# A change to a kernel

A Trainium2 kernel in Tile. Each change is traced through the code before it is run; then its result is given, and at the end why.

## The inputs

From the reference program:

~~~python
D_MODEL = 1024
BATCH = 1
SEQ = 128
DEPTH = 2
DEC_BATCH = 1
DEC_SEQ = 512
PAST_LEN = 128
GRID_W = 64
N_AH_LAYERS = (DEPTH + 1) // 2
N_ML_LAYERS = DEPTH // 2
A_HEADS = 4
A_KV_HEADS = 2
A_GROUP = A_HEADS // A_KV_HEADS
A_HEAD_DIM = 128
A_Q = A_HEADS * A_HEAD_DIM
A_KV = A_KV_HEADS * A_HEAD_DIM
Q_BLOCK = 128
ROPE_THETA = 10000.0
HY_CH = D_MODEL // 2
HY_BANDS = 8
HY_EMB = 1 + 2 * HY_BANDS
HY_W = 64
HY_TARGET = 1e-2
HY_FAST_PCT = 0.3
HY_SLOW_PCT = 1.5
HY_MAX_DECAY = math.log(HY_TARGET) / HY_FAST_PCT
HY_MIN_DECAY = math.log(HY_TARGET) / HY_SLOW_PCT
AH_IN = A_Q + 2 * A_KV + 3 * HY_CH
AH_OUT = A_Q + HY_CH
ML_HEADS = 8
ML_HEAD_DIM = D_MODEL // ML_HEADS
ML_W = ML_HEADS * ML_HEAD_DIM
ML_IN = 4 * ML_W + 4 * ML_HEADS
ML_CHUNK = 64
D_FF = 2816
NORM_EPS = 1e-6
NEG_BIG = -1e30
kernel_name = 'hybrid_diffusion_step'
~~~

The reference program's inputs, by name, type and shape:

~~~text
x_prompt: float32 [1, 128, 1024]
x_sample: float32 [1, 512, 1024]
cache_attn_k: float32 [1, 1, 128, 2, 128]
cache_attn_v: float32 [1, 1, 128, 2, 128]
state_mlstm_C: float32 [1, 1, 2, 8, 128, 128]
state_mlstm_n: float32 [1, 1, 2, 8, 128]
state_mlstm_m: float32 [1, 1, 2, 8]
c: float32 [1, 1024]
c_ctx: float32 [1024]
w_mod: float32 [2, 1024, 6144]
b_mod: float32 [2, 6144]
norm_mix_pre: float32 [2, 1024]
norm_mix_post: float32 [2, 1024]
norm_ffn_pre: float32 [2, 1024]
norm_ffn_post: float32 [2, 1024]
ffn_w_up: float32 [2, 1024, 5632]
ffn_conv_w: float32 [2, 3, 5632]
ffn_conv_b: float32 [2, 5632]
ffn_w_down: float32 [2, 2816, 1024]
ah_w_in: float32 [1, 1024, 2560]
ah_w_out: float32 [1, 1024, 1024]
attn_q_norm: float32 [1, 128]
attn_k_norm: float32 [1, 128]
hy_conv_w: float32 [1, 3, 1536]
hy_conv_b: float32 [1, 1536]
hy_w1: float32 [1, 17, 64]
hy_b1: float32 [1, 64]
hy_w2: float32 [1, 64, 64]
hy_b2: float32 [1, 64]
hy_w3: float32 [1, 64, 1024]
hy_b3: float32 [1, 1024]
hy_sin_freq: float32 [1, 2, 64]
hy_skip: float32 [1, 512]
ml_w_in: float32 [1, 1024, 4128]
ml_b_gates: float32 [1, 32]
ml_conv_w: float32 [1, 3, 2048]
ml_conv_b: float32 [1, 2048]
ml_head_norm: float32 [1, 1024]
ml_w_out: float32 [1, 1024, 1024]
~~~

## The kernel

This version passes the check below. Parts that the changes do not touch are left out, as marked.

~~~python
import math
from contextlib import ExitStack
import numpy as np
import concourse.bass as bass
import concourse.tile as tile
from concourse import mybir
from concourse._compat import with_exitstack
F32 = mybir.dt.float32
FR = mybir.dt.float32r
I32 = mybir.dt.int32
AF = mybir.ActivationFunctionType
ALU = mybir.AluOpType
AX = mybir.AxisListType
P = 128
D = 1024
KT = D // P
LS, LP = 512, 128
T = LS + LP
NTT = T // P
# ... lines 20 to 45 left out
NV = _n
# ... lines 47 to 91 stand in the diff
                self.advance()
# ... lines 93 to 105 stand in the diff
    rp = ctx.enter_context(tc.tile_pool(name="rp", bufs=11))
    pp = ctx.enter_context(tc.tile_pool(name="pp", bufs=45))
# ... lines 108 to 114 stand in the diff
            nc.sync.dma_start(t, src)
# ... lines 116 to 118 left out
    def row(name, dt=F32):
        return rp.tile([P, D], dt, tag="row", name=name)
# ... lines 121 to 145 stand in the diff
    nc.vector.memset(ones, 1.0)
# ... lines 147 to 163 left out
    def mm3(out, lhs, rhs, first=True, last=True):
        for q, (a, b) in enumerate(SPLIT3):
            MM(out, lhs[a], rhs[b], first and q == 0, last and q == 2)
    PARTS = ((0, CUT, P), (CUT, T, 512))
# ... lines 168 to 173 stand in the diff
                yield
    def fm_task(src, act, name, evac, needs=()):
        def run(w):
            od.need(needs)
            od.take("mm")
            ps = mm(name)
# ... lines 180 to 186 stand in the diff
        def early(n):
            def run(w):
                od.need(needs_a)
                od.take("mm")
                st[n] = (mm(specs[n][1]), w)
                yield from fm_part(st[n][0], w, act, 0)
            return Task(run, specs[n][0], hold=True)
        def late(n):
            def run(_):
                od.need(needs_b)
# ... lines 197 to 203 stand in the diff
    def tm_tasks(lhs, src, nk, tiles, name, finish, prep=None, needs=lambda k: ()):
        pss = {}
        def make(k):
            def run(w):
                od.need(needs(k))
                for i in tiles:
                    if k == 0:
# ... lines 211 to 216 stand in the diff
                            MM(pss[i][:, s], a[x], w[y][:, s], k == 0 and q == 0, k == nk - 1 and q == 2)
                    if k == nk - 1:
                        finish(pss[i], i)
                    yield
            return Task(run, src(k), prep=None if prep is None else (lambda: prep(k)))
# ... lines 222 to 239 left out
    def mod_gate(l, s, r):
        for g in range(2):
            t = row(f"gw{l}{s}{g}")
            for n in range(2):
                c = slice(n * 512, n * 512 + 512)
                yield "aux"
# ... lines 246 to 253 stand in the diff
        if s in (2, 5):
# ... lines 255 to 268 stand in the diff
            MM(pt[:, 2 * k : 2 * k + 2], r[0:5, k * P : (k + 1) * P], V("comb", 0, 2, 0, 5))
        m = const([P, KT, 2], f"mod_{l}{s}")
        pt3 = pt[:, 0:16].rearrange("p (k s) -> p k s", s=2)
        if s in (1, 4):
            g = V(("g_mix" if s == 1 else "g_ffn") + str(l), 0, 8).unsqueeze(2)
# ... lines 274 to 280 stand in the diff
        st = {}
        def make(n, k):
            def run(w):
# ... lines 284 to 289 stand in the diff
                           k == 0 and j == 0 and q == 0, k == 3 and j == 1 and q == 1)
                if k == 3:
                    if n == 0:
# ... lines 293 to 299 stand in the diff
            src = A["w_mod"][l, k * 256 : (k + 1) * 256, s * D + n * 512 : s * D + n * 512 + 512]
            return Task(run, src.rearrange("(j p) c -> p j c", p=P))
# ... lines 302 to 316 stand in the diff
            yield "aux"
            ps = aux(f"{name}t{b}")
            for q in range(4):
                k = 4 * b + q
                TR(ps[:, q * P : (q + 1) * P], sq[:, k * P : (k + 1) * P])
            sh, gs = mods[l, s], mods[l, s + 1]
            for q in range(4):
                k = 4 * b + q
                t = ps[:, q * P : (q + 1) * P]
                nc.vector.tensor_scalar(t, t, gs[:, k, g : g + 1], sh[:, k, g : g + 1], op0=ALU.mult, op1=ALU.add)
# ... lines 327 to 334 stand in the diff
        t = row(name + "t")
        ss = small(name + "ss", 1)
        nc.scalar.activation(t, ps, AF.Square, accum_out=ss)
# ... lines 338 to 353 stand in the diff
# ... lines 354 to 359 left out
        nc.vector.tensor_scalar(x, ps, V(bname, 0, 1, 0, HW), V(fname, 0, 1, 0, HW), op0=ALU.add, op1=ALU.mult)
# ... lines 361 to 372 left out
    def forward(ft, src_c, src_s, cols, C, S, name):
        n = cols.stop - cols.start
        for comp, src, dst in ((0, src_c, C), (1, src_s, S)):
# ... lines 376 to 385 left out
            if comp == 0:
# ... lines 387 to 394 stand in the diff
        for n, (fn, bn) in enumerate((("hf0", "hb1"), ("hf1", "hb2"))):
            yield "mm"
            ps = mm(f"hyp{n}")
# ... lines 398 to 408 stand in the diff
        for b in range(5):
# ... lines 410 to 417 left out
# ... lines 418 to 430 stand in the diff
            yield from forward(ft, hs, hd, c, gc, gs, f"g{ft}")
            G.append((gc, gs))
        gp = row("gp")
        yield "mm"
        ps = mm("gpp")
# ... lines 436 to 442 stand in the diff
    def gated_value(i, z1, zv):
        vx[i] = page(f"vx{i}")
        nc.vector.tensor_tensor(vx[i][:, 0:T], z1[:, 0:T], zv[:, 0:T], op=ALU.mult)
# ... lines 446 to 459 stand in the diff
# ... lines 460 to 463 left out
    def inverse(i, ab, yp):
        ch = slice(i * P, (i + 1) * P)
        cl = (i % 2) * P
        ps = mm(f"iy{i}")
# ... lines 468 to 476 left out
        nc.vector.scalar_tensor_tensor(ys, ys, V("hskip", i), ps[:, 0:LS].rearrange("p (a t) -> p t a", a=2),
# ... lines 478 to 484 stand in the diff
        G, gp = hy["G"], hy["gp"]
        yield "mm"
        ps = mm("vpp")
        for q in range(2):
# ... lines 489 to 502 stand in the diff
            ab = [page(f"ab{hf}{q}")[:, 0:512] for q in range(4)]
            for ft in range(2):
# ... lines 505 to 518 left out
# ... lines 519 to 537 stand in the diff
    def attn_setup():
        at["rope"] = page("rope")[:, 0:512].rearrange("p (i a b) -> p i a b", i=4, a=2)
        nc.sync.dma_start(at["rope"], A["rope"])
        at["qkg"] = row("qkg")[:, 0:768].rearrange("p (a b) -> p a b", a=6)
# ... lines 542 to 551 left out
    def qkv_evac(ps, i):
        nc.scalar.copy(at["v"][i], ps[:, 768:1024])
        six = lambda x: x.rearrange("p (a b) -> p a b", a=6)
        sq = row(f"qsq{i}")
        n3 = six(sq[:, 0:768])
        nc.scalar.activation(sq[:, 0:768], ps[:, 0:768], AF.Square)
# ... lines 558 to 560 left out
# ... lines 561 to 573 stand in the diff
# ... lines 574 to 579 left out
# ... lines 580 to 589 stand in the diff
            pt = aux(f"qkt{i}{g}")
            for a in range(3):
                TR(pt[:, a * P : (a + 1) * P], o3[:, 3 * g + a, :])
            for a in range(3):
# ... lines 594 to 601 stand in the diff
        h, nm = 2 * kv + a, f"{2 * kv + a}{i}"
        tk = slice(i * P, (i + 1) * P)
        nk = 5 if i < 4 else 1
        ps = mm(f"s{nm}")
        q = [x[:, tk] for x in at["qT"][h]]
        if i < 4:
            mm3(ps[:, 0:512], q, [x[:, 0:LS] for x in at["kT"][kv]])
            mm3(ps[:, 512:640], q, [x[:, kv, :] for x in at["kc"]])
        else:
            mm3(ps[:, 0:P], q, [x[:, LS:T] for x in at["kT"][kv]])
        s = ps[:, 0 : nk * P]
        mx, su, rr = small(f"mx{nm}", 1), small(f"su{nm}", 1), small(f"rr{nm}", 1)
        nc.vector.tensor_reduce(mx, s, axis=AX.X, op=ALU.max)
# ... lines 615 to 628 stand in the diff
            pt = mm(f"pt{kv}{i}{a}")
            for b in range(nk):
# ... lines 631 to 637 stand in the diff
            h, tk = 2 * kv + a, slice(i * P, (i + 1) * P)
            po = aux(f"po{kv}{i}{a}")
            for b in range(nk):
                v = at["v"][(b if b < 4 else 5) if i < 4 else 4]
                MM(po[:, 0:P], v[:, kv * P : (kv + 1) * P], pth[u][:, b * P : (b + 1) * P], b == 0, b == nk - 1)
            del pth[u]
# ... lines 644 to 671 stand in the diff
# ... lines 672 to 678 left out
    def act_keys(tag, l, tiles):
        return [(tag, l, i) for i in tiles]
    def up_specs(l, act, hid):
        specs = []
        st = {}
        def gate(j):
            def f(ps):
                g = conv(ps, f"fw{l}", f"fb{l}", j, 2 * NJ, f"zg{l}{j}")
                nc.scalar.activation(g[:, 0:T], g[:, 0:T], AF.Gelu)
                st[j] = g
            return f
        def value(j):
            def f(ps):
                v = conv(ps, f"fw{l}", f"fb{l}", NJ + j, 2 * NJ, f"zu{l}{j}")
                hid[j] = page(f"hid{l}{j}")
                nc.gpsimd.tensor_tensor(hid[j][:, 0:T], st.pop(j)[:, 0:T], v[:, 0:T], op=ALU.mult)
# ... lines 695 to 730 left out
        def __init__(self, name):
            self.name, self.t = name, None
# ... lines 733 to 742 left out
    def gates(pg):
# ... lines 744 to 750 stand in the diff
# ... lines 751 to 757 left out
# ... lines 758 to 764 stand in the diff
            nc.vector.tensor_tensor_scan(d(b_[rows]), d(cm[rows]), d(lf[rows]), 0.0, ALU.mult, ALU.add)
            nc.vector.tensor_tensor_scan(d(m_[rows, 0:LS]), d(lf[rows, 0:LS]), d(gi[rows, 0:LS]),
# ... lines 767 to 773 stand in the diff
# ... lines 774 to 779 left out
# ... lines 780 to 786 stand in the diff
        nc.scalar.activation(ws, ws, AF.Exp)
# ... lines 788 to 794 stand in the diff
# ... lines 795 to 797 left out
        sel = cst.tile([104, R], FR, tag="sel", name="sel")
        nc.scalar.copy(sel, V("idst", 0, 40, 0, 104))
        wsd = page("wsd")[:R, 0:80].rearrange("p (d h c) -> p d h c", d=2, h=8)
# ... lines 801 to 807 stand in the diff
            ps = aux(f"colp{cc[0]}")
            for c in cc:
                for q, src in enumerate((aa, wi, em, wt)):
                    o = (c - cc[0]) * 160 + q * R
# ... lines 812 to 825 stand in the diff
    hp = {}
    def head_specs(h):
        def silu2(m, key, name):
            def f(ps):
                z = conv(ps, "mw", "mb", m, 16, "z" + name)
                th = page("t" + name)
                nc.scalar.activation(th[:, 0:T], z[:, 0:T], AF.Tanh, scale=0.5)
                nc.vector.scalar_tensor_tensor(z[:, 0:T], th[:, 0:T], 1.0, z[:, 0:T], op0=ALU.add, op1=ALU.mult)
                hp[h, key] = z
# ... lines 835 to 839 left out
        def ogate(ps):
# ... lines 841 to 847 stand in the diff
                (A["w_ml"][24 + h], f"mo{h}", ogate)]
    def head_mix(h):
# ... lines 850 to 853 left out
        ps = mm(f"vT{h}")
        for c in range(5):
# ... lines 856 to 864 stand in the diff
            TR(ps[:, c * P : (c + 1) * P], k[:, c * P : (c + 1) * P])
        kw = []
        for d in range(2):
            t = page(f"kw{h}{d}")
# ... lines 869 to 876 stand in the diff
            s = slice(c * P, (c + 1) * P)
# ... lines 878 to 885 stand in the diff
            yield "mm"
            mb = mm(f"mb{h}{d}")
            lhs = bc(sel[:, g : g + 1], [104, P])
            MM(mb[:, 0:LS], lhs, mhl[:, 0:LS])
            MM(mb[:, LS:T], lhs, mhl[:, LS:T])
            w = page(f"w{h}{d}")
            for c in range(5):
# ... lines 893 to 903 stand in the diff
            seq = list(range(4)) if d == 0 else [3, 2, 1, 0]
            cb = page(f"cb{nm}")[:, 0:516].rearrange("p (c e) -> p c e", c=4)
            nc.sync.dma_start(cb[:, seq[0], :], A["C0"][d, h])
            yield "aux"
            pd = aux(f"dl{nm}")
            for n in range(3):
                c = seq[n]
                MM(pd[:, n * 129 : n * 129 + 129], kw[d][:, c * P : (c + 1) * P], v1[:, c, :])
            for n in range(3):
# ... lines 913 to 919 stand in the diff
            MM(pc[:, P : P + 1], kw[d][:, LS:T], v1[:, 4, P : P + 1])
            co = page(f"co{nm}")
# ... lines 922 to 929 stand in the diff
            t4 = ps.rearrange("p (c e) -> p c e", c=4)
            for c in range(4):
# ... lines 932 to 939 stand in the diff
            for c in range(4):
                MM(i4[:, c, 0:129], w[:, c * P : (c + 1) * P], v1[:, c, :])
            yield "aux"
            pin = aux(f"pi{nm}")
# ... lines 944 to 951 stand in the diff
            nc.vector.tensor_tensor(dn, dn, col[:, :, 2, g], op=ALU.max)
            nc.vector.reciprocal(dn, dn)
            if d == 0:
                nc.vector.tensor_tensor(c5(hs[:, 0:T]), nu[:, :, 0:P], bc(dn.unsqueeze(2), [P, 5, P]), op=ALU.mult)
# ... lines 956 to 962 stand in the diff
        for c in range(5):
# ... lines 964 to 979 stand in the diff
    tasks = []
    act0 = Lazy("a0")
    tasks += mod_tasks(0, 0) + mod_tasks(0, 1)
    zz = {}
    def u_spec(m):
        def f(ps):
            z = conv(ps, "hw", "hb", m, 12, f"zh{m}")
            zz[m] = z
# ... lines 988 to 994 stand in the diff
    def hyena_rest():
        yield [("vt", i) for i in range(4)]
        yield from long_conv()
# ... lines 998 to 1002 left out
    for half in ((0, 1), (2, 3), (4,)):
        qs.append(tm_tasks(lambda k, i: [x[:, i * P : (i + 1) * P] for x in act0[k]],
                           lambda k: A["w_in0"][k * P : (k + 1) * P, 0:D], KT, half, f"qkv{half[0]}",
                           lambda ps, i: od.spawn(qkv_evac(ps, i))))
    def begin_attn(_):
        od.need([("mix", i) for i in range(4, 8)])
# ... lines 1009 to 1015 stand in the diff
    tasks += [Task(spawn_attn)] + md[12:]
    xs = [None] * NTT
# ... lines 1018 to 1047 left out
    def issue(n):
        while state["dma"] < min(n, len(wt_tasks)):
            t = wt_tasks[state["dma"]]
            t.raw = wp.tile([P, 1024], F32, tag="raw", name=f"wr{state['dma']}")
            three = len(t.src.shape) == 3
            nc.sync.dma_start(t.raw.rearrange("p (j c) -> p j c", j=2) if three else t.raw, t.src)
            state["dma"] += 1
# ... lines 1055 to 1077 left out
    nc.sync.dma_start(hy["w3"][: HW + 1, :], A["hy_w3"])
# ... lines 1079 to 1098 stand in the diff
        prefetch()
        for _ in t.run(t.w):
            od.pump()
        if t.src is not None and not t.hold:
# ... lines 1103 to 1143 left out
    row = np.repeat(np.arange(LS // 64), 64).astype(np.float32)
# ... lines 1145 to 1253 left out
~~~

## The check

Each version is built for the chip and then run in the instruction-level simulator with its race detector on. The run must end, and the outputs must be finite and agree with the reference within bounds. A version can fail by a data race, a semaphore race, a deadlock, NaN or inf, wrong values, a read of memory that it has not written, or a refusal by the build. The simulator fills memory that was never written with NaN and refuses most reads of bytes that still belong to an earlier tile. Tile gives a tile its slot at its first write; tiles of one tag take their slots in the order in which the code first writes them, while other ready work may be reordered; a deadlock over slots is found when the kernel is built.

## Change 1, to the kernel above

~~~diff
--- before.py
+++ after.py
@@ -47,45 +47,99 @@
 def bc(ap, shape):
     return ap.broadcast_to(list(shape))
 class Order:
+    LAT = 60.0
     def __init__(self):
-        self.clock = 0.0
+        self.t = dict.fromkeys(("PE", "DVE", "ACT", "POOL", "SP"), 0.0)
+        self.wrote = {}
+        self.last = {}
         self.sides = []
         self.ready = set()
         self.cap = {"mm": 3, "aux": 2}
-        self.side_cap = dict(self.cap)
-        self.live = {"mm": 0, "aux": 0}
-    def spawn(self, gen, delay=0.0):
-        self.sides.append([self.clock + delay, gen, ()])
-    def free(self, s):
-        if isinstance(s[2], str):
-            return self.live[s[2]] < self.side_cap[s[2]]
-        return all(k in self.ready for k in s[2])
-    def take(self, kind):
-        while self.live[kind] >= self.cap[kind]:
-            self.advance()
+        self.slots = {k: [0.0] * n for k, n in self.cap.items()}
+        self.fin = 0.0
+    @property
+    def clock(self):
+        return self.t["PE"]
+    @staticmethod
+    def blocks(ap):
+        d = ap.ap
+        pitch = d[0][0] or 1
+        lo = hi = ap.offset % pitch if pitch > 1 else 0
+        for st, n in d[1:]:
+            if st > 0:
+                hi += st * (n - 1)
+            else:
+                lo += st * (n - 1)
+        return ap.name, range(lo // P, hi // P + 1)
+    def avail(self, aps):
+        t = 0.0
+        for ap in aps:
+            nm, bl = self.blocks(ap)
+            w = self.wrote.get(nm)
+            if w:
+                t = max([t] + [w[q] for q in bl if q in w])
+        return t
+    def issue(self, eng, cost, outs, ins, lat=0.0):
+        t = max(self.t[eng], self.avail(ins) + self.LAT)
+        for o in outs:
+            t = max(t, self.last.get(o.name, (0.0, ""))[0] if self.last.get(o.name, (0.0, ""))[1] != eng else 0.0)
+        e = t + cost
+        self.t[eng] = e
+        f = e + lat
+        for o in outs:
+            nm, bl = self.blocks(o)
+            w = self.wrote.setdefault(nm, {})
+            for q in bl:
+                w[q] = f
+        for o in list(outs) + list(ins):
+            x = self.last.get(o.name)
+            if x is None or x[0] < f:
+                self.last[o.name] = (f, eng)
+        self.fin = max(self.fin, f)
+    def spawn(self, gen, after=()):
+        self.sides.append([max(self.clock, self.avail(after)), gen, ()])
+    def when(self, s):
+        r = s[2]
+        if isinstance(r, str):
+            return max(s[0], min(self.slots[r])) if self.slots[r] else None
+        return s[0] if all(k in self.ready for k in r) else None
     def step(self, s):
+        keep, self.fin = self.fin, 0.0
         s[2] = ()
         try:
             d = next(s[1])
         except StopIteration:
             self.sides = [x for x in self.sides if x is not s]
+            self.fin = keep
             return
+        s[0] = max(self.fin, s[0])
         if isinstance(d, (list, str)):
             s[2] = d
-        else:
-            s[0] = self.clock + (d or 0.0)
+        elif d is not None:
+            s[0] = self.clock + d
+        self.fin = keep
     def pump(self):
         while True:
-            due = [s for s in self.sides if s[0] <= self.clock and self.free(s)]
-            if not due:
+            for s in self.sides:
+                w = self.when(s)
+                if w is not None and w <= self.clock:
+                    self.step(s)
+                    break
+            else:
                 return
-            self.step(due[0])
+    def first(self):
+        return min(((w, n) for n, w in enumerate(map(self.when, self.sides)) if w is not None), default=(None, 0))
     def advance(self):
-        ok = [x for x in self.sides if self.free(x)]
-        assert ok, (self.live, [(x[1].__name__, x[2]) for x in self.sides])
-        s = min(ok, key=lambda x: x[0])
-        self.clock = max(self.clock, s[0])
-        self.step(s)
+        w, n = self.first()
+        assert w is not None, [(x[1].__name__, x[2]) for x in self.sides]
+        self.step(self.sides[n])
+    def until(self, t):
+        self.pump()
+        while True:
+            w, n = self.first()
+            if w is None or w >= max(t, self.clock):
+                return
+            self.step(self.sides[n])
     def need(self, keys):
         for k in keys:
             while k not in self.ready:
@@ -93,13 +147,74 @@
     def drain(self):
         while self.sides:
             self.advance()
+    def take(self, kind):
+        while not self.slots[kind]:
+            self.advance()
+        self.until(min(self.slots[kind]))
+    def got(self, kind, ap):
+        assert self.slots[kind], ap.name
+        t = min(self.slots[kind])
+        self.slots[kind].remove(t)
+        self.last[ap.name] = (t, "")
+    def gave(self, kind, ap):
+        self.slots[kind].append(self.last[ap.name][0])
+class Lane:
+    def __init__(self, od, engine, key):
+        self.od, self.engine, self.key = od, engine, key
+    def cost(self, op, outs, ins):
+        n = 1
+        for d in max(outs + ins, key=lambda a: a.free_size()).shape[1:]:
+            n *= d
+        psum = any(str(a.space) == bass.MemoryType.PSUM for a in outs + ins)
+        if self.key == "DVE":
+            if op in ("tensor_scalar", "tensor_copy") and not psum:
+                return 0.52 * n + 70 + (60 if len(ins) > 1 else 0)
+            return 1.04 * n + (130 if psum else 70)
+        if self.key == "ACT":
+            return 0.833 * n + 95 + (145 if len(ins) > 1 else 0)
+        if op == "tensor_tensor":
+            return 2.3 * n + 25
+        return 1.05 * n + 25
+    def __getattr__(self, op):
+        f = getattr(self.engine, op)
+        def call(*args, **kw):
+            r = f(*args, **kw)
+            isap = lambda a: hasattr(a, "free_size")
+            aps = [a for a in args if isap(a)]
+            ins = aps[1:] + [a for k, a in kw.items() if isap(a) and k != "accum_out"]
+            outs = aps[:1] + [a for k, a in kw.items() if k == "accum_out"]
+            if op == "dma_start":
+                t = self.od.t
+                n = outs[0].nbytes()
+                self.od.issue("SP", 70.0, [], [])
+                self.od.dma = max(getattr(self.od, "dma", 0.0), self.od.t["SP"], self.od.avail(ins)) + n / 400.0
+                f_ = self.od.dma + 2000.0
+                for o in outs:
+                    nm, bl = self.od.blocks(o)
+                    w = self.od.wrote.setdefault(nm, {})
+                    for q in bl:
+                        w[q] = f_
+                self.od.fin = max(self.od.fin, f_)
+                return r
+            self.od.issue(self.key, self.cost(op, outs, ins), outs, ins)
+            LOG.append((r.ins.name, self.key, self.od.t[self.key]))
+            return r
+        self.__dict__[op] = call
+        return call
+LOG = []
 class Task:
     def __init__(self, run, src=None, prep=None, hold=False):
         self.run, self.src, self.prep, self.hold = run, src, prep, hold
         self.w = None
+class Bunch:
+    def __init__(self, nc, od):
+        self.tensor = nc.tensor
+        self.vector, self.scalar = Lane(od, nc.vector, "DVE"), Lane(od, nc.scalar, "ACT")
+        self.gpsimd, self.sync = Lane(od, nc.gpsimd, "POOL"), Lane(od, nc.sync, "SP")
 @with_exitstack
 def hybrid_step(ctx: ExitStack, tc: tile.TileContext, A: dict, O: dict):
-    nc = tc.nc
+    od = Order()
+    nc = Bunch(tc.nc, od)
     ctx.enter_context(tc.manual_schedule())
     cst = ctx.enter_context(tc.tile_pool(name="cst", bufs=1))
     wp = ctx.enter_context(tc.tile_pool(name="wp", bufs=3))
@@ -108,7 +223,6 @@
     sp = ctx.enter_context(tc.tile_pool(name="sp", bufs=24))
     mmp = ctx.enter_context(tc.tile_pool(name="mmp", bufs=3, space=bass.MemoryType.PSUM))
     auxp = ctx.enter_context(tc.tile_pool(name="auxp", bufs=2, space=bass.MemoryType.PSUM))
-    od = Order()
     def const(shape, name, src=None, dt=F32):
         t = cst.tile(shape, dt, tag=name, name=name)
         if src is not None:
@@ -121,25 +235,26 @@
     def small(name, n=64, dt=F32):
         return sp.tile([P, 64], dt, tag="sm", name=name)[:, :n]
     def mm(name):
-        assert od.live["mm"] < 3, name
-        od.live["mm"] += 1
-        return mmp.tile([P, 1024], F32, tag="mm", name=name)
+        t = mmp.tile([P, 1024], F32, tag="mm", name=name)
+        od.got("mm", t)
+        return t
     def aux(name):
-        assert od.live["aux"] < 2, name
-        od.live["aux"] += 1
-        return auxp.tile([P, 512], F32, tag="aux", name=name)
-    def done(kind):
-        od.live[kind] -= 1
+        t = auxp.tile([P, 512], F32, tag="aux", name=name)
+        od.got("aux", t)
+        return t
     def MM(out, lhsT, rhs, start=True, stop=True):
-        nc.tensor.matmul(out, lhsT, rhs, start=start, stop=stop)
+        r = nc.tensor.matmul(out, lhsT, rhs, start=start, stop=stop)
         n = 1
         for d in rhs.shape[1:]:
             n *= d
         t = max(107.0, n / 2.4 + 2.5)
-        od.clock += t if rhs.dtype == FR else max(214.0, 4 * n / 2.4 + 5.0)
+        t = t if rhs.dtype == FR else max(214.0, 4 * n / 2.4 + 5.0)
+        od.issue("PE", t, [out], [lhsT, rhs], 100.0)
+        LOG.append((r.ins.name, "PE", od.t["PE"]))
     def TR(out, in_, idn=None):
-        nc.tensor.transpose(out, in_, ident if idn is None else idn)
-        od.clock += 107.0
+        r = nc.tensor.transpose(out, in_, ident if idn is None else idn)
+        od.issue("PE", 107.0, [out], [in_], 100.0)
+        LOG.append((r.ins.name, "PE", od.t["PE"]))
     vec = const([P, NV], "vec", A["vec"])
     ident = const([P, P], "ident", A["ident"])
     ones = const([P, P], "ones")
@@ -168,6 +283,8 @@
     def fm_part(ps, w, act, part):
         c0, c1, o = PARTS[part]
         for k in range(KT):
+            if k % 2 == 0:
+                od.until(od.avail([x[:, k * P : (k + 2) * P] for x in w] + [x[:, c0:c1] for x in act[k] + act[k + 1]]))
             mm3(ps[:, o : o + c1 - c0], [x[:, k * P : (k + 1) * P] for x in w],
                 [x[:, c0:c1] for x in act[k]], k == 0, k == KT - 1)
             if k % 2:
@@ -180,7 +297,7 @@
             yield from fm_part(ps, w, act, 0)
             yield from fm_part(ps, w, act, 1)
             evac(ps[:, P : P + T])
-            done("mm")
+            od.gave("mm", ps)
         return Task(run, src)
     def fm_head(specs, act, needs_a, needs_b):
         st = [None] * len(specs)
@@ -197,7 +314,7 @@
                 ps, w = st[n]
                 yield from fm_part(ps, w, act, 1)
                 specs[n][2](ps[:, P : P + T])
-                done("mm")
+                od.gave("mm", ps)
                 release()
             return Task(run)
         return [early(n) for n in range(len(specs))] + [late(n) for n in range(len(specs))]
@@ -211,6 +328,7 @@
                         od.take("mm")
                         pss[i] = mm(f"{name}_{i}")
                     a = lhs(k, i)
+                    od.until(od.avail(list(w) + list(a)))
                     for q, (x, y) in enumerate(SPLIT3):
                         for n in range(2):
                             s = slice(n * 512, n * 512 + 512)
@@ -246,8 +364,8 @@
                 pb = aux(f"modb{l}{s}{g}{n}")
                 MM(pb, bc(V("comb", g, 1, 0, 5), [5, P]), r[0:5, c])
                 nc.scalar.copy(t[:, c], pb)
-                done("aux")
-                yield 900
+                od.gave("aux", pb)
+                yield
             mods[l, s, g] = t
         od.ready.add(("mod", l, s))
     def mod_finish(l, s, r, later):
@@ -255,14 +373,14 @@
             post = row(f"modn{l}{s}")
             nc.sync.dma_start(post[0:5, :], A["post_mix" if s == 2 else "post_ffn"][l])
             nc.vector.tensor_tensor(r[0:5, :], r[0:5, :], post[0:5, :], op=ALU.mult)
-            yield 3000
+            yield
             if later:
                 mods[l, s] = r
                 od.ready.add(("modr", l, s))
             else:
                 yield from mod_gate(l, s, r)
             return
-        yield 2500
+        yield
         yield "aux"
         pt = aux(f"modt{l}{s}")
         for k in range(KT):
@@ -274,7 +392,7 @@
             nc.vector.scalar_tensor_tensor(m, pt3, 1.0, bc(g, [P, KT, 2]), op0=ALU.add, op1=ALU.mult)
         else:
             nc.vector.tensor_copy(m, pt3)
-        done("aux")
+        od.gave("aux", pt)
         mods[l, s] = m
         od.ready.add(("mod", l, s))
     def mod_tasks(l, s, later=False):
@@ -284,6 +402,7 @@
                 if k == 0:
                     od.take("aux")
                     st["acc"] = aux(f"mod{l}{s}{n}")
+                od.until(od.avail(w))
                 for j in range(2):
                     for q in range(2):
                         MM(st["acc"][0:4, :], cs[:, 2 * k + j, :], w[q][:, j * 512 : j * 512 + 512],
@@ -293,7 +412,7 @@
                         st["r"] = row(f"modr{l}{s}")
                         nc.sync.dma_start(st["r"][4:5, :], A["b_mod"][l : l + 1, s * D : (s + 1) * D])
                     nc.scalar.copy(st["r"][0:4, n * 512 : n * 512 + 512], st["acc"][0:4, :])
-                    done("aux")
+                    od.gave("aux", st["acc"])
                     if n == 1:
                         od.spawn(mod_finish(l, s, st["r"], later))
                 yield
@@ -302,15 +421,17 @@
         return [make(n, k) for n in range(2) for k in range(4)]
     def new_act(name):
         return [(page(f"{name}h{k}", FR), page(f"{name}l{k}", FR)) for k in range(KT)]
-    def pre_norm(x, i, l, s, act, name, key):
+    def pre_norm(x, i, l, s, act, name, key, junk=None):
         g = 0 if i < 4 else 1
-        sq = row(name + "sq")
+        sq = row(name + "sq") if junk is None else junk
         ss = small(name + "ss", 1)
         nc.scalar.activation(sq, x, AF.Square, accum_out=ss)
-        yield 1200
+        yield
         r = rsqrt(ss, 1, 1.0 / D, name)
+        if junk is not None:
+            sq = x
         nc.scalar.mul(sq, x, r)
-        yield 2300
+        yield
         yield [("mod", l, s), ("mod", l, s + 1)]
         tk = slice(i * P, (i + 1) * P)
         for b in range(2):
@@ -327,8 +448,8 @@
             for q in range(4):
                 k = 4 * b + q
                 split(act[k][0][:, tk], act[k][1][:, tk], ps[:, q * P : (q + 1) * P])
-            done("aux")
-            yield 300
+            od.gave("aux", ps)
+            yield
         od.ready.add(key)
     def boundary(ps, i, l, s, xs, nxt, name, key):
         g = 0 if i < 4 else 1
@@ -338,16 +459,16 @@
         if xs[i] is None:
             xs[i] = row(f"x{i}")
             nc.sync.dma_start(xs[i], A["x"][i * P : (i + 1) * P, :])
-        yield 1200
+        yield
         r = rsqrt(ss, 1, 1.0 / D, name)
         yield [("mod", l, s)]
         nc.vector.scalar_tensor_tensor(t, ps, r, mods[l, s, g], op0=ALU.mult, op1=ALU.mult)
-        done("mm")
+        od.gave("mm", ps)
         nc.vector.tensor_tensor(xs[i], xs[i], t, op=ALU.add)
         if nxt is None:
             nc.sync.dma_start(O["y"][i * P : (i + 1) * P, :], xs[i])
             return
-        yield 3300
+        yield
         yield from pre_norm(xs[i], i, l + (s == 5), 3 if s == 2 else 0, nxt, name + "n", key)
     pi2 = 2.0 * math.pi
     C1 = 6.28125
@@ -387,8 +508,8 @@
                 nc.vector.tensor_tensor(dst[:, n : 2 * n], ps[:, 0:n], t, op=ALU.subtract)
             else:
                 nc.vector.scalar_tensor_tensor(dst[:, n : 2 * n], ps[:, 0:n], -1.0, t, op0=ALU.mult, op1=ALU.add)
-            done("mm")
-            yield 1000
+            od.gave("mm", ps)
+            yield
     def filters():
         z, w, w3 = hy["z"], hy["w"], hy["w3"]
         src, wt = z[:HE], w[:HE, 0:HW]
@@ -398,11 +519,11 @@
             MM(ps[:HW, 0:512], wt, src[:, 0:512])
             MM(ps[:HW, 512:T], wt, src[:, 512:T])
             x = sin_arg(ps[:HW, 0:T], fn, bn, f"hys{n}")
-            done("mm")
+            od.gave("mm", ps)
             h = page(f"hyh{n}")
             nc.scalar.activation(h[:HW, :T], x, AF.Sin)
             src, wt = h[:HW], w[:HW, HW : 2 * HW]
-            yield 6500
+            yield
         nc.vector.memset(h[HW : HW + 1, :T], 1.0)
         hs, hd = [], []
         c = slice(0, HC)
@@ -418,13 +539,14 @@
             nc.scalar.copy(fb[:, c], ps[:, 512:1024])
             nc.vector.tensor_tensor(s_[:, c], ps[:, 0:512], fb[:, c], op=ALU.add)
             nc.vector.tensor_tensor(d_[:, c], ps[:, 0:512], fb[:, c], op=ALU.subtract)
-            done("mm")
+            od.gave("mm", ps)
             nc.gpsimd.tensor_tensor(s_[:, c], s_[:, c], win[:, c], op=ALU.mult)
             nc.gpsimd.tensor_tensor(d_[:, c], d_[:, c], win[:, c], op=ALU.mult)
             hs.append(s_)
             hd.append(d_)
-            yield 600
+            yield
         yield 2500
+        yield act_keys("am", 0, range(NTT))
         G = []
         for ft in range(2):
             gc, gs = row(f"gc{ft}"), row(f"gs{ft}")
@@ -436,7 +558,7 @@
         for q, s_ in enumerate((hs[4], hd[4])):
             MM(ps[:, q * 512 : q * 512 + 512], hy["dfp"][:, q * P : (q + 1) * P], s_[:, c])
         nc.scalar.copy(gp, ps)
-        done("mm")
+        od.gave("mm", ps)
         hy["G"], hy["gp"] = G, gp
         od.ready.add("G")
     vx, vt, yv, mix = {}, {}, {}, {}
@@ -446,14 +568,14 @@
         if not vt:
             for b in range(5):
                 vt[b] = page(f"vt{b}")
-        yield 4500
+        yield
         yield "mm"
         ps = mm(f"vxt{i}")
         for b in range(5):
             TR(ps[:, b * P : (b + 1) * P], vx[i][:, block(b)])
         for b in range(5):
             nc.scalar.copy(vt[b][:, i * P : (i + 1) * P], ps[:, b * P : (b + 1) * P])
-        done("mm")
+        od.gave("mm", ps)
         od.ready.add(("vt", i))
     def load_idft():
         hy["dfi"] = [row(f"dfi{q}") for q in range(2)]
@@ -478,7 +600,7 @@
                                        op0=ALU.mult, op1=ALU.add)
         nc.vector.scalar_tensor_tensor(vx[i][:, LS:T], vx[i][:, LS:T], V("hskip", i), ps[:, LS:T],
                                        op0=ALU.mult, op1=ALU.add)
-        done("mm")
+        od.gave("mm", ps)
         od.ready.add(("y", i))
     def long_conv():
         yield ["G"]
@@ -489,14 +611,14 @@
             MM(ps[:, q * 512 : q * 512 + 512], hy["dfp"][:, q * P : (q + 1) * P], vt[4][:, 0:HC])
         vp = row("vpc")
         nc.scalar.copy(vp, ps)
-        done("mm")
+        od.gave("mm", ps)
         yp = (page("ypr")[:, 0:512], page("ypi")[:, 0:512])
         for n, (u, v, op) in enumerate(((0, 512, ALU.subtract), (512, 0, ALU.add))):
             tq = page(f"vpt{n}")[:, 0:512]
             nc.vector.tensor_tensor(yp[n], vp[:, 0:512], gp[:, u : u + 512], op=ALU.mult)
             nc.gpsimd.tensor_tensor(tq, vp[:, 512:1024], gp[:, v : v + 512], op=ALU.mult)
             nc.vector.tensor_tensor(yp[n], yp[n], tq, op=op)
-        yield 600
+        yield
         pend = None
         for hf in range(2):
             cols = slice(hf * 256, hf * 256 + 256)
@@ -519,19 +641,19 @@
                 nc.vector.tensor_tensor(ab[2][:, o], m1[:, a], m1[:, b], op=ALU.subtract)
                 nc.vector.tensor_tensor(ab[1][:, o], C[:, a], C[:, b], op=ALU.subtract)
                 nc.vector.tensor_tensor(ab[3][:, o], C[:, a], C[:, b], op=ALU.add)
-                yield 4000
+                yield
             if hf == 0:
                 load_idft()
-            yield 3000
+            yield
             for i in (2 * hf, 2 * hf + 1):
                 yield "mm"
                 inverse(i, ab, yp)
-                yield 500
+                yield
     def hy_out(i, z):
         yield [("y", i)]
         nc.gpsimd.tensor_tensor(z[:, 0:T], z[:, 0:T], vx[i][:, 0:T], op=ALU.mult)
         mix[4 + i] = (page(f"mxh{4 + i}", FR), page(f"mxl{4 + i}", FR))
-        yield 3000
+        yield
         split(mix[4 + i][0][:, 0:T], mix[4 + i][1][:, 0:T], z[:, 0:T])
         od.ready.add(("mix", 4 + i))
     at = {}
@@ -561,13 +683,13 @@
         nc.vector.tensor_tensor(n3, six(ps[:, 0:768]), bc(r.unsqueeze(2), [P, 6, P]), op=ALU.mult)
         if i == 4:
             nc.sync.dma_start(O["new_v"], at["v"][i])
-        done("mm")
-        yield 2500
+        od.gave("mm", ps)
+        yield
         nc.vector.tensor_tensor(n3, n3, at["qkg"], op=ALU.mult)
         if i == 4:
             nc.sync.dma_start(O["new_k"], sq[:, 512:768])
             o3 = n3
-            yield 1500
+            yield
         else:
             o = row(f"qro{i}")
             o3 = six(o[:, 0:768])
@@ -580,10 +702,10 @@
             nc.gpsimd.tensor_tensor(u, x1, s, op=ALU.mult)
             nc.vector.tensor_tensor(o3[:, :, 0:64], x1, c, op=ALU.mult)
             nc.vector.tensor_tensor(o3[:, :, 64:128], x2, c, op=ALU.mult)
-            yield 1500
+            yield
             nc.vector.tensor_tensor(o3[:, :, 0:64], o3[:, :, 0:64], t, op=ALU.subtract)
             nc.vector.tensor_tensor(o3[:, :, 64:128], o3[:, :, 64:128], u, op=ALU.add)
-            yield 2500
+            yield
         tk = slice(i * P, (i + 1) * P)
         for g in range(2):
             yield "aux"
@@ -594,8 +716,8 @@
                 h = 3 * g + a
                 dst = at["qT"][h] if h < NH else at["kT"][h - NH]
                 split(dst[0][:, tk], dst[1][:, tk], pt[:, a * P : (a + 1) * P])
-            done("aux")
-            yield 300
+            od.gave("aux", pt)
+            yield
         od.ready.add(("qk", i))
     scale = DH ** -0.5
     def scores(kv, i, a):
@@ -615,14 +737,11 @@
         nc.vector.tensor_scalar(mx, mx, -scale, None, op0=ALU.mult)
         p = page(f"p{nm}")[:, 0 : nk * P]
         nc.scalar.activation(p, s, AF.Exp, bias=mx, scale=scale, accum_out=su)
-        done("mm")
+        od.gave("mm", ps)
         return p, su, rr
     def attend():
         units = [(kv, i, a) for kv in range(2) for i in range(NTT) for a in range(2)]
-        pth = {}
-        def weights(p, su, rr):
-            nc.vector.reciprocal(rr, su)
-            nc.vector.tensor_scalar(p, p, rr, None, op0=ALU.mult)
+        pth, seen = {}, {}
         def transposed(u, p):
             kv, i, a = u
             nk = 5 if i < 4 else 1
@@ -631,7 +750,7 @@
                 TR(pt[:, b * P : (b + 1) * P], p[:, b * P : (b + 1) * P])
             pth[u] = page(f"pt{kv}{i}{a}")
             nc.scalar.copy(pth[u][:, 0 : nk * P], pt[:, 0 : nk * P])
-            done("mm")
+            od.gave("mm", pt)
         def values(u):
             kv, i, a = u
             nk = 5 if i < 4 else 1
@@ -644,28 +763,27 @@
             if h not in mix:
                 mix[h] = (page(f"mxh{h}", FR), page(f"mxl{h}", FR))
             split(mix[h][0][:, tk], mix[h][1][:, tk], po[:, 0:P])
-            done("aux")
-            if i == NTT - 1:
+            od.gave("aux", po)
+            seen[h] = seen.get(h, 0) + 1
+            if seen[h] == NTT:
                 od.ready.add(("mix", h))
-        yield [("qk", j) for j in range(NTT)]
-        live = {}
-        n = len(units)
-        for t in range(n + 3):
-            if t < n:
-                yield "mm"
-                live[t] = scores(*units[t])
-                yield 300
-            if 0 <= t - 1 < n:
-                weights(*live[t - 1])
-            if 0 <= t - 2 < n:
-                yield "mm"
-                transposed(units[t - 2], live[t - 2][0])
-                del live[t - 2]
-                yield 300
-            if 0 <= t - 3 < n:
-                yield "aux"
-                values(units[t - 3])
-                yield 300
+        def unit(u):
+            kv, i, a = u
+            nk = 5 if i < 4 else 1
+            yield [("qk", j) for j in (range(NTT - 1) if i < 4 else (4,))]
+            yield "mm"
+            p, su, rr = scores(*u)
+            yield
+            nc.vector.reciprocal(rr, su)
+            nc.vector.tensor_scalar(p, p, rr, None, op0=ALU.mult)
+            yield
+            yield "mm"
+            transposed(u, p)
+            yield
+            yield "aux"
+            values(u)
+        for u in units:
+            od.spawn(unit(u))
     def out_proj(mix, wname, order, l, nxt, xs, halves, name):
         r = []
         key = lambda k: ("mix", l, order[k]) if l else ("mix", order[k])
@@ -744,7 +862,7 @@
         gi, gf = page("gi")[:R, :T], page("gf")[:R, :T]
         nc.scalar.activation(gi, pg[0:R], AF.Identity, bias=V("gb", 0, 1, 0, R))
         nc.scalar.activation(gf, pg[64 : 64 + R], AF.Identity, bias=V("gb", 0, 1, 64, 64 + R))
-        od.spawn(gate_chain(gi, gf), 500)
+        od.spawn(gate_chain(gi, gf))
     def gate_chain(gi, gf):
         cm = page("cm")[:R, :T]
         nc.sync.dma_start(cm, A["cmask"])
@@ -758,7 +876,7 @@
         nc.vector.scalar_tensor_tensor(t1, gf, -1.0, gf, op0=ALU.mult, op1=ALU.max)
         nc.scalar.activation(t1, t1, AF.Exp, scale=-1.0)
         nc.scalar.activation(t1, t1, AF.Ln, bias=1.0)
-        yield 3000
+        yield
         nc.vector.scalar_tensor_tensor(lf, gf, 0.0, t1, op0=ALU.min, op1=ALU.subtract)
         f8, b8 = slice(0, 8), slice(32, 40)
         for rows, d in ((f8, lambda ap: ap), (b8, lambda ap: ap[:, ::-1])):
@@ -767,7 +885,7 @@
                                          V("m0", 0, 1, rows.start, rows.stop), ALU.add, ALU.max)
             nc.vector.tensor_tensor_scan(d(m_[rows, LS:T]), d(lf[rows, LS:T]), d(gi[rows, LS:T]), 0.0,
                                          ALU.add, ALU.max)
-            yield 2500
+            yield
         nc.sync.dma_start(O["new_m"][0:8, :], m_[0:8, T - 1 : T])
         nc.sync.dma_start(O["new_m"][8:16, :], m_[32:40, LS : LS + 1])
         nc.vector.tensor_copy(mp[f8, 0:1], V("m0", 0, 1, 0, 8))
@@ -780,7 +898,7 @@
         ng, aa = page("negM")[:R, :T], page("aa")[:R, :T]
         nc.vector.tensor_tensor(ng, b_, m_, op=ALU.subtract)
         nc.vector.tensor_tensor(aa, gi, b_, op=ALU.subtract)
-        yield 2500
+        yield
         wi, em, wt = page("wi")[:R, :T], page("em")[:R, :T], page("wt")[:R, :T]
         nc.vector.tensor_tensor(c5(wi), c5(ng), bc(mp.unsqueeze(2), [R, 5, P]), op=ALU.add)
         nc.vector.tensor_tensor(c5(wt), c5(aa), bc(dm.unsqueeze(2), [R, 5, P]), op=ALU.add)
@@ -788,7 +906,7 @@
         nc.scalar.activation(em, m_, AF.Exp, scale=-1.0)
         nc.scalar.activation(wi, wi, AF.Exp)
         nc.scalar.activation(wt, wt, AF.Exp)
-        yield 2500
+        yield
         nc.vector.tensor_scalar(wi, wi, 0.5, None, op0=ALU.mult)
         nc.vector.tensor_scalar(wt, wt, 0.5 * kscale, None, op0=ALU.mult)
         mhl = page("mhl", FR)[:104, :T]
@@ -801,7 +919,7 @@
         for d in range(2):
             nc.vector.tensor_tensor(wsd[:, d], bc(ident[:R, 32 * d : 32 * d + 8].unsqueeze(2), [R, 8, 5]),
                                     bc(ws.unsqueeze(1), [R, 8, 5]), op=ALU.mult)
-        yield 2000
+        yield
         col = row("col")[:, 0:800].rearrange("p (c q g) -> p c q g", c=5, q=4)
         for cc in ((0, 1, 2), (3, 4)):
             yield "aux"
@@ -812,14 +930,14 @@
                     TR(ps[:, o : o + R], src[:, c * P : (c + 1) * P], ident[:R, :R])
             nc.scalar.copy(col[:, cc[0] : cc[-1] + 1],
                            ps[:, 0 : 160 * len(cc)].rearrange("p (c q g) -> p c q g", c=len(cc), q=4))
-            done("aux")
-            yield 300
+            od.gave("aux", ps)
+            yield
         yield "aux"
         ps = aux("wsp")
         MM(ps[:, 0:80], ones[:R, :], wsd.rearrange("p d h c -> p (d h c)"))
         wsb = cst.tile([P, 2, 8, 5], F32, tag="wsb", name="wsb")
         nc.scalar.copy(wsb.rearrange("p d h c -> p (d h c)"), ps[:, 0:80])
-        done("aux")
+        od.gave("aux", ps)
         ml.update(mhl=mhl, sel=sel, col=col, wsb=wsb)
         od.ready.add("gates")
     mix1 = {}
@@ -841,7 +959,7 @@
             o = page(f"mos{h}")
             nc.scalar.activation(o[:, 0:T], ps, AF.Tanh, scale=0.5)
             hp[h, "o"] = o
-            od.spawn(head_mix(h), 500)
+            od.spawn(head_mix(h), [o[:, 0:T]])
         return [(A["w_ml"][h], f"mq{h}", silu2(h, "q", f"mq{h}")),
                 (A["w_ml"][8 + h], f"mk{h}", silu2(8 + h, "k", f"mk{h}")),
                 (A["w_ml"][16 + h], f"mv{h}", value),
@@ -856,9 +974,9 @@
             TR(ps[:, c * P : (c + 1) * P], v[:, c * P : (c + 1) * P])
         v1 = page(f"v1{h}")[:, 0:645].rearrange("p (c e) -> p c e", c=5)
         nc.scalar.copy(v1[:, :, 0:P], c5(ps[:, 0:T]))
-        done("mm")
+        od.gave("mm", ps)
         nc.gpsimd.memset(v1[:, :, P : P + 1], 1.0)
-        yield 1000
+        yield
         yield "mm"
         ps = mm(f"kT{h}")
         for c in range(5):
@@ -869,8 +987,8 @@
             nc.vector.tensor_tensor(c5(t[:, 0:T]), c5(ps[:, 0:T]),
                                     bc(col[:, :, 3, 32 * d + h].unsqueeze(2), [P, 5, P]), op=ALU.mult)
             kw.append(t)
-        done("mm")
-        yield 2000
+        od.gave("mm", ps)
+        yield
         yield "mm"
         ps = mm(f"ST{h}")
         for c in range(5):
@@ -878,8 +996,8 @@
             MM(ps[:, s], k[:, s], q[:, s])
         ssb = page(f"ss{h}")
         nc.scalar.activation(ssb[:, 0:T], ps[:, 0:T], AF.Copy, scale=0.25 * kscale)
-        done("mm")
-        yield 1000
+        od.gave("mm", ps)
+        yield
         ww = []
         for d in range(2):
             g = 32 * d + h
@@ -893,11 +1011,11 @@
                 s = slice(c * P, (c + 1) * P)
                 nc.vector.scalar_tensor_tensor(w[:, s], mb[:, s], col[:, c, 0, g : g + 1], msk[:, d, :],
                                                op0=ALU.add, op1=ALU.add)
-            done("mm")
+            od.gave("mm", mb)
             nc.scalar.activation(w[:, 0:T], w[:, 0:T], AF.Exp)
             nc.gpsimd.tensor_tensor(w[:, 0:T], w[:, 0:T], ssb[:, 0:T], op=ALU.mult)
             ww.append(w)
-            yield 1500
+            yield
         hs = page(f"hs{h}")
         for d in range(2):
             g, w, nm = 32 * d + h, ww[d], f"{h}{d}"
@@ -913,7 +1031,7 @@
                 c = seq[n]
                 nc.vector.scalar_tensor_tensor(cb[:, seq[n + 1], :], cb[:, c, :], wsb[:, d, h, c : c + 1],
                                                pd[:, n * 129 : n * 129 + 129], op0=ALU.mult, op1=ALU.add)
-            done("aux")
+            od.gave("aux", pd)
             yield "aux"
             pc = aux(f"pc{nm}")
             MM(pc[:, 0:P], v1[:, 4, 0:P], kw[d][:, LS:T])
@@ -922,8 +1040,8 @@
             nc.scalar.copy(co[:, 0:P], pc[:, 0:P])
             nc.sync.dma_start(O["new_C"][d, h], co[:, 0:P])
             nc.vector.tensor_copy(ml["n"][:, 8 * d + h : 8 * d + h + 1], pc[:, P : P + 1])
-            done("aux")
-            yield 1500
+            od.gave("aux", pc)
+            yield
             yield "mm"
             nu = page(f"nu{nm}")[:, 0:645].rearrange("p (c e) -> p c e", c=5)
             ps = mm(f"it{nm}")
@@ -932,8 +1050,8 @@
                 MM(t4[:, c, 0:129], q[:, c * P : (c + 1) * P], cb[:, c, :])
             nc.vector.tensor_tensor(nu[:, 0:4, :], t4[:, :, 0:129],
                                     bc(col[:, 0:4, 1, g].unsqueeze(2), [P, 4, 129]), op=ALU.mult)
-            done("mm")
-            yield 1200
+            od.gave("mm", ps)
+            yield
             yield "mm"
             ps = mm(f"in{nm}")
             i4 = ps.rearrange("p (c e) -> p c e", c=4)
@@ -944,8 +1062,8 @@
             MM(pin[:, 0:129], w[:, LS:T], v1[:, 4, :])
             nc.vector.tensor_tensor(nu[:, 0:4, :], nu[:, 0:4, :], i4[:, :, 0:129], op=ALU.add)
             nc.scalar.copy(nu[:, 4, :], pin[:, 0:129])
-            done("mm")
-            done("aux")
+            od.gave("mm", ps)
+            od.gave("aux", pin)
             dn = small(f"dn{nm}", 5)
             den = nu[:, :, P : P + 1].rearrange("p c e -> p (c e)")
             nc.vector.scalar_tensor_tensor(dn, den, -1.0, den, op0=ALU.mult, op1=ALU.max)
@@ -956,7 +1074,7 @@
             else:
                 nc.vector.tensor_tensor(nu[:, :, 0:P], nu[:, :, 0:P], bc(dn.unsqueeze(2), [P, 5, P]), op=ALU.mult)
                 nc.gpsimd.tensor_tensor(c5(hs[:, 0:T]), c5(hs[:, 0:T]), nu[:, :, 0:P], op=ALU.add)
-            yield 1500
+            yield
         yield 2500
         ss = small(f"hss{h}", 5)
         sq = page(f"hsq{h}")
@@ -964,16 +1082,16 @@
             s = slice(c * P, (c + 1) * P)
             nc.scalar.activation(sq[:, s], hs[:, s], AF.Square, accum_out=ss[:, c : c + 1])
         nc.gpsimd.tensor_scalar(o[:, 0:T], o[:, 0:T], 0.5, 0.5, op0=ALU.mult, op1=ALU.add)
-        yield 2000
+        yield
         r = rsqrt(ss, 5, 1.0 / DH, f"hn{h}")
         nc.vector.tensor_tensor(c5(hs[:, 0:T]), c5(hs[:, 0:T]), bc(r.unsqueeze(2), [P, 5, P]), op=ALU.mult)
-        yield 2500
+        yield
         yield "mm"
         ps = mm(f"hT{h}")
         for c in range(5):
             TR(ps[:, c * P : (c + 1) * P], hs[:, c * P : (c + 1) * P])
         nc.vector.scalar_tensor_tensor(o[:, 0:T], ps[:, 0:T], V("mnorm", h), o[:, 0:T], op0=ALU.mult, op1=ALU.mult)
-        done("mm")
+        od.gave("mm", ps)
         mix1[h] = (page(f"mmh{h}", FR), page(f"mml{h}", FR))
         split(mix1[h][0][:, 0:T], mix1[h][1][:, 0:T], o[:, 0:T])
         od.ready.add(("mix", 1, h))
@@ -988,7 +1106,7 @@
             if m >= 8:
                 od.spawn(gated_value(m - 8, zz.pop(m - 4), zz.pop(m)))
                 if m == 11:
-                    od.spawn(hyena_rest(), 6000)
+                    od.spawn(hyena_rest())
             elif m < 4:
                 od.spawn(hy_out(m, zz.pop(m)))
         return (A["w_u"][m], f"u{m}", f)
@@ -1009,7 +1127,7 @@
         attn_setup()
         yield
     def spawn_attn(_):
-        od.spawn(attend(), 9000)
+        attend()
         yield
     md = [t for s in (2, 3, 4) for t in mod_tasks(0, s)]
     tasks += qs[0][:-1] + [Task(begin_attn)] + qs[0][-1:] + qs[1] + weave(qs[2], md[:12], 0)
@@ -1079,20 +1197,20 @@
     issue(3)
     hy["dft"] = [row(f"dft{q}") for q in range(2)]
     hy["dfp"] = page("dftp")
-    od.spawn(filters(), 1000)
+    od.spawn(filters())
     def load_filters():
         for q in range(2):
             nc.sync.dma_start(hy["dft"][q], A["dft_s"][q])
         nc.sync.dma_start(hy["dfp"][:, 0:256], A["dft_p"])
         yield
     def prologue_x():
+        junk = row("junk")
         for i in range(NTT):
             x = row(f"xa{i}")
             nc.sync.dma_start(x, A["x"][i * P : (i + 1) * P, :])
-            od.spawn(pre_norm(x, i, 0, 0, act0(), f"pn0_{i}", ("am", 0, i)), 3000)
-            yield 4000
-    od.spawn(load_filters(), 3000)
-    od.spawn(prologue_x(), 6000)
+            od.spawn(pre_norm(x, i, 0, 0, act0(), f"pn0_{i}", ("am", 0, i), junk), [x])
+    od.spawn(load_filters())
+    prologue_x()
     for t in tasks:
         if t.src is not None:
             state["cur"] = wt_tasks.index(t)
~~~

### Trace

Step 1, hunks in order.
- `Order`: the single clock becomes one modelled time per engine, with `wrote`, `last` and `slots` instead of `live`; `take`, `got`, `gave`, `until` and `first` are new.
- `Lane`, `Bunch`: wrap the vector, scalar, gpsimd and sync engines, forward each call and keep a cost.
- `mm`, `aux`: PSUM tags of 3 and 2 slots, counted by `got`; every printed `done` becomes `od.gave`.
- `fm_part`, `tm_tasks`, `mod_tasks`: an `od.until` before matmuls.
- `pre_norm`: optional `junk` row, scaling then in place in `x`.
- `filters`: an extra wait on `act_keys("am", 0, range(NTT))` before the G transforms.
- `attend`: 20 spawned `unit` generators instead of one pipeline; `seen` counts tiles.
- Gates, heads, hyena: `yield n` mostly becomes `yield`; spawns lose delays.
- Prologue: `prologue_x()` and `attend()` are called directly.

Step 2. Does a direct call of `prologue_x()` only create a generator? Its old `yield 4000` is removed and no other yield remains in its body, so it executes. In `attend`, the only yields sit inside the nested `unit`, so `attend()` executes its final loop and spawns the 20 units. `spawn_attn` keeps its own `yield`, which makes `t.run(t.w)` iterable. Both calls do their work.

Step 3. Are the new names bound? `act_keys` is defined in the body before `od.spawn(filters())`, and a generator looks it up when stepped. The keys are `("am", 0, i)`, exactly what `prologue_x` passes to `pre_norm`. `od` now exists before `Bunch`, and `ones`, `vec` and `ident` use the wrapped `nc` after that. `Lane.__getattr__` forwards all arguments unchanged, so the operands reaching each engine are the old ones. Attributes such as `free_size`, `nbytes` and `name` are the builder's, and lines that would show them are not printed.

Step 4. Shared `junk`. For i = 0: `activation(sq, x, AF.Square, accum_out=ss)` writes `junk` and `ss`; then `sq = x`, and `nc.scalar.mul(sq, x, r)` scales the row in place, element by element at identical addresses. For i = 1 to 4 the same `junk` is overwritten, all on ScalarE, with no reader of `junk` at all. The transposes read `sq`, now the scaled `xa{i}`. Is raw x wanted afterwards? `boundary` creates a new `x{i}` and loads it from `A["x"]`, since `xs` starts as `[None] * NTT`. Values hold. In `boundary`'s own call `junk` is None, and `sq` remains a separate row, so the residual `xs[i]` is preserved.

Step 5. Rows in the prologue. Five `xa`, `junk` and two `dft` make 8 of 11; a `modr` row or two makes 9 or 10. Previously each tile also had an `sq` row of its own. The G rows (`gc`, `gs` twice, `gp`) start only once every `am` key is set, by which point the `xa` rows have had their last transpose. That is 7 with `dft`. Does the added wait form a cycle? `am` needs mod (0,0) and (0,1), produced by the first main tasks; nothing there needs G. `hyena_rest` needs G later. No cycle.

Step 6. `take` versus `got`. `take("mm")` leaves its while loop with a slot and then calls `until`, which may step sides. Can a side steal the last slot and hold it, making `assert self.slots[kind]` fire? Printed sides that take and give in one step are harmless: scores, transposed, values, `pd`, `pc`, `ST`, `vT`. The exception is `ps = mm(f"in{nm}")` followed by `yield "aux"`. Each running head can hold one `mm`. Where the main flow uses `fm_task`, it holds none when it takes. There, three heads would have to stand at that exact point. A head is spawned once per four feature tasks; one task costs 8 x 3 x (216 + 107) = 7.8 us, so about 31 us per head, which makes three simultaneous holders implausible. For `aux`, no printed side holds one across a yield; the main flow holds one `acc`, leaving one.

Step 7. Accumulation broken by sides run inside `until`? `fm_part` may emit side matmuls between k = 1 and k = 2. Those go to other PSUM tiles, and the Trainium skill's PSUM page says a `first_mm` clears only the bank it writes. `[P, 1024]` fp32 is two banks and `[P, 512]` is one: 3 x 2 + 2 = 8 banks, separate slots. The open group's bits survive. This is the same kind of interleaving, only more of it.

Step 8. Attention readiness. A unit with i < 4 waits for qk 0..3 and reads `kT[:, 0:LS]`, `kc`, and `v` 0..3 and 5. A unit with i = 4 waits for qk 4 and reads `kT[:, LS:T]` and `v[4]`. `qkv_evac` copies `v[i]` in its first step, before it sets the key. `v[5]` and `kc` belong to the setup, partly unprinted and unchanged. The tail key: `seen[h] == NTT` is reached after all five tiles of head h in any order, replacing `i == NTT - 1`, which would be wrong out of order.

Step 9. Slots in attention. Each unit takes `mx`, `su`, `rr` (24 smalls) and pages for `p` and `pt`. Do 20 units all start at once? A score step returns its `mm` slot with the modelled end of the exp, so unit 3 can start no earlier than e0. Unit 0's reciprocal step is also due at e0 and wins by lower n. Unit 0's transpose is due when its scaling ends, about the end of unit 2's reduce plus 600 ns, before e2. So scores run about four units ahead: near 5 x 3 = 15 smalls, and 5 `p` plus 2 or 3 `pt` pages. Smalls fit, with `rsqrt` temporaries besides.

Step 10. Pages at that point: q and k 12, hyena mix 8, attention mix up to 8, plus v and rope. `spawn_attn` follows all of `qs`, so the 16 `act0` pages are past their last matmul. At unit start only mix 0 and 1 are needed, unless i = 4 units run ahead; all 20 share one list and lower indices win. The sum is near the forties at most, under 45 in the usual order, but not formable exactly because the setup is unprinted.

Step 11. Heads. Pages per head, 16 activations and the growing `mix1` are also close to 45 at heads 6 and 7. The new steps resume when the modelled producers finish, so heads do not pile up more than one deep. The total depends on unprinted lines.

Step 12. Remaining edges. `step` restores `fin`; `pump` breaks after altering `sides`; `first` compares (w, n), never generators. `until` returns once nothing is due. Tensor dependencies stay with Tile; a poor estimate changes the emitted order.

Step 13. Weighing. No wrong operand or missing writer was found in the printed lines. The riskiest new access is the shared `junk` with the in-place scaling of `xa`, closed by `sq = x` and the fresh load in `boundary`. The remaining risk is a slot cycle on pages or rows from the altered order, met when the kernel is built. The forecast is a pass, with deadlock as the main alternative.

Verdict before the run: it passes the check (chance of passing: 66 in 100).

### Result

The version passed the check.

## Why change 1 passed

A near version deadlocked:

~~~text
DeadlockException: Deadlock detected!
Tile wr12_287 (needed by I-288, InstDMACopy from kernel.py::181) is waiting for a slot of tag 'raw' of pool 'wp' (bufs=3); all of that tag's slots are held by wr10_232, wr11_242, wr9_221.
Tile pn0_3sq_273 (needed by I-275, InstActivation from kernel.py::181) is waiting for a slot of tag 'row' of pool 'rp' (bufs=11); all of that tag's slots are held by dft0_104, dft1_105, hyw3_93, modr00_214, pn0_0sq_207, pn0_1sq_246, pn0_2sq_268, xa1_205, xa2_244, xa3_266, xa4_271.
If the tiles on a line above must be live at the same time, raise bufs= for their tag or give some of them another tag.
  line 1356, in kernel: with tile.TileContext(nc) as tc:
~~~

From that version to this one:

~~~diff
--- before.py
+++ after.py
@@ -422,11 +422,13 @@
     def new_act(name):
         return [(page(f"{name}h{k}", FR), page(f"{name}l{k}", FR)) for k in range(KT)]
-    def pre_norm(x, i, l, s, act, name, key):
+    def pre_norm(x, i, l, s, act, name, key, junk=None):
         g = 0 if i < 4 else 1
-        sq = row(name + "sq")
+        sq = row(name + "sq") if junk is None else junk
         ss = small(name + "ss", 1)
         nc.scalar.activation(sq, x, AF.Square, accum_out=ss)
         yield
         r = rsqrt(ss, 1, 1.0 / D, name)
+        if junk is not None:
+            sq = x
         nc.scalar.mul(sq, x, r)
         yield
@@ -545,4 +547,5 @@
             yield
         yield 2500
+        yield act_keys("am", 0, range(NTT))
         G = []
         for ft in range(2):
@@ -1202,11 +1205,11 @@
         yield
     def prologue_x():
+        junk = row("junk")
         for i in range(NTT):
             x = row(f"xa{i}")
             nc.sync.dma_start(x, A["x"][i * P : (i + 1) * P, :])
-            od.spawn(pre_norm(x, i, 0, 0, act0(), f"pn0_{i}", ("am", 0, i)), [x])
-            yield
+            od.spawn(pre_norm(x, i, 0, 0, act0(), f"pn0_{i}", ("am", 0, i), junk), [x])
     od.spawn(load_filters())
-    od.spawn(prologue_x())
+    prologue_x()
     for t in tasks:
         if t.src is not None:
~~~

The tightest place is the `row` tag, `bufs=11`, in the prologue. In the near version each `pre_norm` took its own `sq` row. The message lists all eleven slots: `dft0`, `dft1`, `hyw3`, `modr00`, three `sq` rows and `xa1` to `xa4`. `pn0_3sq` has none left. The `sq` rows are held until the transposes, behind `yield [("mod", l, s), ("mod", l, s + 1)]`. One `mod_tasks` call makes 2 x 4 = 8 weight tasks, so `wr12` belongs to the second, (0,1), and those mods are unfinished. Likely the ScalarE activation that waits for `pn0_3sq` blocks later work that would free the `raw` slots.

This version writes the squares into one shared `junk`, and `sq = x` scales in place. The set is five `xa`, `junk`, two `dft` and `hyw3`: 9, plus one or two `modr`, 10 or 11. That just fits.

The filters' `gc` and `gs` pairs and `gp` would take up to five more, at least 12 with the five `xa` and two `dft` even if `junk` and `hyw3` have been released by then. `yield act_keys("am", 0, range(NTT))` holds them until all five `xa` rows have had their last transpose emitted. The two versions also differ in that `prologue_x()` is now called directly. No run separates the three differences, so which of them is necessary is not shown. The rule, that a tile waits for a slot of its tag, comes from the message.

On a chip. No chip run of this version is shown, and a pass in the simulator leaves that open.

The trace in hindsight. The forecast was right; step 5 decided it, on a short count. False: step 1 lists `take` among the new methods, but `Order` already had it and the change rewrites it. False: step 6 calls the `in` tile the exception, but `boundary` also keeps an `mm` slot across its yields, until `od.gave("mm", ps)`. False: step 5, "make 8 of 11; a `modr` row or two makes 9 or 10": `hyw3` also holds a row, so 9, then 10 or 11. Step 6, "8 x 3 x (216 + 107) = 7.8 us": output offsets P and 512 with `ps[:, P : P + T]` make the parts 384 and 256 columns, so about 6.5 us a task and 26 per head; its conclusion stands. Steps 9, 10 and 11 rested on estimates and left-out lines. The result settles the slot doubts for this build, in rows, pages and smalls, and that the assert in `got` does not fire.

To carry over. When a change lets several generators park at one wait, list every tile of the tag that is live there, constants loaded elsewhere included, and compare with `bufs`; then check what keeps the next user of that tag from starting first.
